# A change to a kernel

A Trainium2 kernel in raw Bass. Each change is traced through the code before it is run; then its result is given, and at the end why.

## The inputs

From the reference program:

~~~python
D_MODEL = 1024
BATCH = 1
SEQ = 256
DEPTH = 2
CHUNK = 64
N_A = DEPTH // 2
N_B = DEPTH - N_A
N_DENSE = (DEPTH + 1) // 2
N_MOE = DEPTH // 2
GMLP_CHUNK = 128
A_FFN = 6 * D_MODEL
A_HALF = A_FFN // 2
A_GROUPS = 8
A_GROUP_DIM = A_HALF // A_GROUPS
B_HEAD_DIM = 64
B_HEADS = D_MODEL // B_HEAD_DIM
Q_BLOCK = 128
D_FF = ((8 * D_MODEL // 3 + 255) // 256) * 256
N_EXPERTS = 8
TOP_K = 2
D_EXPERT = 7 * D_MODEL // 2
RMS_EPS = 1e-6
NEG_INF = -1e30
DEPTH_2 = 1
MIX_WIDTH = D_MODEL
ATT_HEADS = 8
ATT_HEAD_DIM = 64
ATT_W = ATT_HEADS * ATT_HEAD_DIM
ROPE_DIM = ATT_HEAD_DIM // 4
ROPE_THETA = 500000.0
MOBA_BLOCK = 256
MOBA_TOPK = 3
Q_BLOCK_2 = 64
MLSTM_HEADS = 4
MLSTM_QK_DIM = 64
MLSTM_V_DIM = 128
ML_QK_W = MLSTM_HEADS * MLSTM_QK_DIM
ML_V_W = MLSTM_HEADS * MLSTM_V_DIM
MLSTM_CHUNK = 64
D_FF_2 = 4 * D_MODEL
EPS = 1e-6
IN_SPLITS = (ATT_W, ATT_W, ATT_W, ML_QK_W, ML_QK_W, ML_V_W, ML_V_W, MLSTM_HEADS, MLSTM_HEADS)
_drawn_inputs = setup_inputs
def setup_inputs(seed=0):
    out = dict(first_inputs(seed))
    for name, value in second_inputs(seed + 1).items():
        if name != "x":
            out[name + "_2"] = value
    return out
def setup_inputs(seed=0):
    import zlib
    import numpy as np
    out = dict(_drawn_inputs(seed))
    spreads = {}
    factors = {'kv_norm_g': 8.0,
     'kv_b_f': 2.775,
     'k_norm_g': 2.831,
     'b_norm_g': 3.402,
     'q_norm_g': 8.0,
     'b_igate_2': 64.0,
     'g_mlstm_out_2': 66.917,
     'g_mix_post_2': 54.525,
     'g_mlp_pre_2': 55.826,
     'g_mlp_post_2': 84.64,
     'm_norm_g': 4.067}
    for name, (base, spread) in spreads.items():
        noise = np.random.default_rng([zlib.crc32(name.encode()), seed]).standard_normal(out[name].shape)
        drawn = base * np.exp(spread * noise) if base else spread * noise
        out[name] = __import__('jax').numpy.asarray(drawn.astype(out[name].dtype))
    for name, factor in factors.items():
        out[name] = (out[name] * factor).astype(out[name].dtype)
    return out
~~~

## The kernel

This version passes the check below. Parts that the changes do not touch are left out, as marked.

~~~python
from contextlib import ExitStack
import math
import numpy as np
import concourse.bass as bass
from concourse import mybir
ALU = mybir.AluOpType
ACT = mybir.ActivationFunctionType
F32 = mybir.dt.float32
I32 = mybir.dt.int32
U32 = mybir.dt.uint32
AX_X = mybir.AxisListType.X
P = 128
S = 256
NT = S // P
D = 1024
KD = D // P
BANK = 512
SLAB = KD * BANK
SLOTS = 7
EPS = 1e-6
MASKED = -1e30
A_HALF = 3072
GROUPS = 8
GDIM = A_HALF // GROUPS
GCH = GDIM // P
A_CHUNKS = A_HALF // P
D_FF = 2816
PAIR = BANK // 2
FF_SLABS = D_FF // PAIR
FF_CHUNKS = D_FF // P
HEADS = 16
HD = 64
AUG = HD + 2
KA, QA = 0, HEADS * AUG
VA, GA = 2 * HEADS * AUG, 2 * HEADS * AUG + D
ROW = GA + D
E = 8
D_EXP = 3584
UPS = D_EXP // PAIR
DOWNS = D_EXP // (4 * P)
ATT_H = 8
ML_H = 4
ML_V = 128
Q2, K2, V2, MQ, MK, MV, MO = 0, 512, 1024, 1536, 1792, 2048, 2560
PROJ = 3072
ROPE_HALF = 8
ROPE_THETA = 500000.0
# ... lines 48 to 50 left out
ORDER = [("up", 0), ("up", 1)]
for _p in range(DOWNS - 1):
    ORDER += [("up", 2 * _p + 2), ("up", 2 * _p + 3), ("down", _p)]
ORDER.append(("down", DOWNS - 1))
FILLS = len(ORDER) // SLOTS
assert len(ORDER) == UPS + DOWNS == FILLS * SLOTS
TURNS = ["route" if _g == 1 else (_g if _g == 0 else _g - 1) for _g in range(DOWNS + 1)]
TURN_OF = {what: g for g, what in enumerate(TURNS)}
class Steps:
    def __init__(self, eng, sem):
        self.eng, self.sem, self.n, self.offset = eng, sem, 0, 0
    def then(self, ins):
        ins.then_inc(self.sem, 1)
        self.n += 1
        self.eng.wait_ge(self.sem, self.offset + self.n)
def build(nc, t, out):
    with ExitStack() as ctx:
        def sb(name, shape, dt=F32):
            return ctx.enter_context(nc.sbuf_tensor(name, shape, dt))
        def sem(name):
            return ctx.enter_context(nc.semaphore(name))
        ring = sb("ring", [P, SLOTS * SLAB])
        hT_all = sb("hT_all", [P, 32 * S])
        work_all = sb("work_all", [P, NT * ROW])
        h_all = sb("h_all", [P, NT * D])
        xT_all = sb("xT_all", [P, KD * S])
        xn_all = sb("xn_all", [P, NT * D])
        ident = sb("ident", [P, P])
# ... lines 79 to 82 left out
        gains = sb("gains", [P, 74])
# ... lines 84 to 91 left out
        rounds_i = sb("rounds_i", [P, 2], I32)
# ... lines 93 to 95 left out
        G = [ctx.enter_context(nc.psum_tensor(f"G{i}", [P, BANK], F32)) for i in range(4)]
        SM = [ctx.enter_context(nc.psum_tensor(f"SM{i}", [P, BANK], F32)) for i in range(2)]
        T = [ctx.enter_context(nc.psum_tensor(f"T{i}", [P, BANK], F32)) for i in range(2)]
# ... lines 99 to 109 left out
        def slot(j):
            return ring[:, j * SLAB:(j + 1) * SLAB]
# ... lines 112 to 126 left out
        GC = {"a": 0, "f": 8, "kv": 16, "b": 24, "m": 32, "pre2": 40, "mlp2": 48, "mix": 56, "bs": 64, "kq": 72}
# ... lines 128 to 145 left out
        down_full = sem("down_full")
# ... lines 147 to 183 left out
        qg = Phase("qg", 4, [0, 1])
        bo = Phase("bo", 2, [4, 5], uses=0)
        pr = Phase("pr", PROJ // BANK, [0, 1])
        po = Phase("po", 2, [2, 3], uses=0)
        mu = Phase("mu", FF2_SLABS, [4, 5])
# ... lines 189 to 196 left out
        att1, att2, mls = Attention("att1"), Attention("att2"), Attention("mlstm")
        weights_ready = sem("mlstm_weights_ready")
        out_gate_ready = sem("out_gate_ready")
        x_slot_landed = [sem(f"expert_landed{j}") for j in range(SLOTS)]
        up_full = sem("up_full")
        up_read = sem("up_read")
        e_silu_ready = sem("e_silu_ready")
        down_used = sem("down_used")
        y_full = sem("y_full")
        y_copied = [sem("y_copied_s"), sem("y_copied_v")]
        gather_full = sem("gather_full")
        gathered = [sem("gathered_s"), sem("gathered_v")]
        scatter_full = sem("scatter_full")
        scatter_added = sem("scatter_added")
        pick_ready = sem("pick_ready")
        route_ready = sem("route_ready")
        e_turned = sem("e_turned")
        e_turned_copied = [sem("e_turned_copied_v"), sem("e_turned_copied_s")]
        y_sb = work_all[:, 0:D]
        routeT = work_all[:, 1024:1280]
        pick = work_all[:, 1280:1536].rearrange("p (c s) -> p c s", c=NT)
        route = work_all[:, 1536:1792].rearrange("p (c s) -> p c s", c=NT)
        e_silu = work_all[:, 1792:2304].rearrange("p (b n) -> p b n", b=2)
        e_hid = work_all[:, 2304:2816].rearrange("p (b n) -> p b n", b=2)
        e_hT = work_all[:, 2816:3840].rearrange("p (b n) -> p b n", b=2)
        xg = xT_all[:, 0:KD * P]
        COLS = 2 * E + 1
        logit = routing[:, 0:16].rearrange("p (c e) -> p c e", c=NT)
        top8 = routing[:, 16:32].rearrange("p (c e) -> p c e", c=NT)
# ... lines 226 to 240 left out
        b_in = t["b_w_in"][0].rearrange("(k p) n -> p k n", p=P)
        b_out = t["b_w_out"][0].rearrange("(s k p) n -> s p k n", p=P, k=4)
        m_in = t["m_w_in"][0].rearrange("e (k p) (b n) -> e p k b n", p=P, b=2)
        m_out = t["m_w_out"][0].rearrange("e (s k p) n -> e s p k n", p=P, k=4)
        w_in2 = t["w_in_2"][0].rearrange("(k p) n -> p k n", p=P)
        w_out2 = t["w_out_2"][0].rearrange("(s k p) n -> s p k n", p=P, k=4)
        w_up2 = t["w_up_2"][0].rearrange("(k p) n -> p k n", p=P)
        w_down2 = t["w_down_2"][0].rearrange("(s k p) n -> s p k n", p=P, k=4)
        def cols(j, n):
            return slot(j)[:, 0:KD * n].rearrange("p (k n) -> p k n", k=KD)
        def rows(j, k):
            return slot(j)[:, 0:k * D].rearrange("p (k n) -> p k n", k=k)
        last_scatter = sem("last_scatter")
# ... lines 254 to 260 left out
        def log_sigmoid(dve, V, steps, z, w, dst, ez_ready, ez1_ready, ln_ready, logf_ready, n, z_ready):
# ... lines 262 to 264 left out
            dve.wait_ge(z_ready, n)
            V.scalar_tensor_tensor(out=dst, in0=z, scalar=0.0, in1=w, op0=ALU.min, op1=ALU.subtract).then_inc(logf_ready, 1)
        def softplus(eng, steps, z, w, z_ready, ez_ready, ez1_ready, ln_ready, n):
            eng.wait_ge(z_ready, n)
            steps.then(nc.scalar.activation(w, z, ACT.Abs))
            nc.scalar.activation(w, w, ACT.Exp, scale=-1.0).then_inc(ez_ready, 1)
            eng.wait_ge(ez1_ready, n)
            nc.scalar.activation(w, w, ACT.Ln).then_inc(ln_ready, 1)
        def expert_hidden_free(eng, it, p):
            if p >= 2:
                eng.wait_ge(down_used, it * (DOWNS - 1) + p - 1)
            elif p == 0:
                eng.wait_ge(y_full, it * 2)
            else:
                eng.wait_ge(down_used, it * (DOWNS - 1))
        def second_head_copy(copy, mul, g, bank):
            if g < 12:
                dst = hT[0:HD, 2 * g:2 * g + 2, :]
                src = bank[0:HD, :].rearrange("p (h s) -> p h s", h=2)
                if g < 4 or g >= 10:
                    return mul(dst, src, HD ** -0.5)
                return copy(dst, src)
            return copy(hT[0:2, 2 * g:2 * g + 2, :], bank[0:2, :].rearrange("p (h s) -> p h s", h=2))
        block = ctx.enter_context(nc.Block())
        @block.sync
        def _(sp):
            def stream(ph, load, handover):
                n = len(ph.slots)
                def used(i):
                    if ph.uses:
                        done = mixed_read if ph is au else ph.full
                        sp.wait_ge(done, (i + 1) * ph.uses)
                    else:
                        sp.wait_ge(ph.used, i + 1)
                for j in range(n):
                    handover(j)
                    load(j, j, ph.slots[j])
                whole = ph.slabs // n
                if whole > 1:
                    with sp.Fori(1, whole) as i:
                        for j in range(n):
                            used(i * n + (j - n))
                            load(i * n + j, j, ph.slots[j])
                for s in range(whole * n, ph.slabs):
                    used(s - n)
                    load(s, s % n, ph.slots[s % n])
            def plain(ph, src):
                def load(s, j, at):
                    sp.dma_start(cols(at, BANK), src[:, :, bass.ds(s * BANK, BANK)]).then_inc(ph.landed[j], 16)
                return load
            def down(ph, src, k):
                def load(s, j, at):
                    sp.dma_start(rows(at, k), src[bass.ds(s, 1)].rearrange("s p k n -> p (s k) n")).then_inc(ph.landed[j], 16)
                return load
# ... lines 319 to 325 left out
            def load_pair(s, j, at):
                sp.dma_start(slot(at).rearrange("p (k b n) -> p k b n", k=KD, b=2)[:, :, 0, :],
                             f_in[:, :, bass.ds(s * PAIR, PAIR)]).then_inc(fu.landed[j], 16)
                sp.dma_start(slot(at).rearrange("p (k b n) -> p k b n", k=KD, b=2)[:, :, 1, :],
                             f_in[:, :, bass.ds(s * PAIR + D_FF, PAIR)]).then_inc(fu.landed[j], 16)
            free = lambda j: None
            stream(av, load_v, free)
            stream(au, load_u, free)
            stream(ao, down(ao, a_out, 4), free)
            stream(fu, load_pair, lambda j: sp.wait_ge(av.full, 2 * av.slabs))
            stream(fo, down(fo, f_out, 2), lambda j: sp.wait_ge(mixed_read, 2 * au.slabs))
            stream(kv, plain(kv, kv_w), lambda j: sp.wait_ge(down_full, 4))
            stream(qg, plain(qg, b_in), lambda j: sp.wait_ge(fu.full, 2 * fu.slabs))
            stream(bo, down(bo, b_out, 4), lambda j: sp.wait_ge(kv.full, 2 * kv.slabs))
            def occupant(it, n):
                kind, s = ORDER[n]
                if kind == "up":
                    sp.wait_ge(up_full, it * UPS + s + 1)
                elif s < DOWNS - 1:
                    sp.wait_ge(down_used, it * (DOWNS - 1) + s + 1)
                else:
                    sp.wait_ge(y_full, it * 2 + 2)
            def fill(e, n):
                kind, s = ORDER[n]
                j = n % SLOTS
                if kind == "up":
                    for b in range(2):
                        sp.dma_start(slot(j).rearrange("p (k b n) -> p k b n", k=KD, b=2)[:, :, b, :],
                                     m_in[bass.ds(e, 1), :, :, b, s * PAIR:(s + 1) * PAIR].rearrange("e p k n -> p (e k) n")
                                     ).then_inc(x_slot_landed[j], 16)
                else:
                    for b in range(2):
                        sp.dma_start(rows(j, 4)[:, 2 * b:2 * b + 2, :],
                                     m_out[bass.ds(e, 1), s, :, 2 * b:2 * b + 2, :].rearrange("e p k n -> p (e k) n")
                                     ).then_inc(x_slot_landed[j], 16)
            for n in range(len(ORDER)):
                if n in (0, 1):
                    sp.wait_ge(qg.full, 2 * qg.slabs)
                elif n in (2, 3):
                    sp.wait_ge(down_full, 8)
                elif n in (4, 5):
                    sp.wait_ge(down_full, 12)
                elif n >= SLOTS:
                    occupant(0, n - SLOTS)
                fill(0, n)
            def expert_loop(first, count, expert):
                with sp.Fori(0, count) as i:
                    for n in range(len(ORDER)):
                        if n < SLOTS:
                            occupant(i + (first - 1), n - SLOTS + len(ORDER))
                        else:
                            occupant(i + first, n - SLOTS)
                        fill(i + expert, n)
            expert_loop(1, E - 1, 1)
            sp.wait_ge(rounds_ready, 1)
            rounds = sp.value_load(rounds_i[0:1, 0:1], min_val=1, max_val=2)
            last = sp.value_load(rounds_i[0:1, 1:2], min_val=E - 1, max_val=2 * E - 1)
            with sp.If(rounds > 1):
                expert_loop(E, E, 0)
            def after_experts(j):
                kind, s = ORDER[len(ORDER) - SLOTS + j]
                if kind == "up":
                    sp.wait_ge(up_full, last * UPS + s + 1)
                elif s < DOWNS - 1:
                    sp.wait_ge(down_used, last * (DOWNS - 1) + s + 1)
                else:
                    sp.wait_ge(y_full, last * 2 + 2)
            stream(pr, plain(pr, w_in2), lambda j: after_experts(pr.slots[j]))
            stream(po, down(po, w_out2, 4), lambda j: after_experts(po.slots[j]))
            stream(mu, plain(mu, w_up2), lambda j: after_experts(mu.slots[j]))
            stream(md, down(md, w_down2, 4), lambda j: sp.wait_ge(pr.full, 2 * pr.slabs))
            for c in range(NT):
                sp.wait_ge(h_ready, 22 + 2 * c)
# ... lines 399 to 419 left out
        def _(act):
# ... lines 421 to 459 left out
                    def copy(bank, j=j):
                        for dst, gc in outs:
                            for k in (2 * j, 2 * j + 1):
                                src = bank[:, (k % 2) * S:(k % 2 + 1) * S]
                                if gc is None:
                                    ins = nc.scalar.copy(dst[:, k, :], src)
                                else:
                                    ins = nc.scalar.mul(dst[:, k, :], src, gains[:, gc + k:gc + k + 1])
                        return ins
# ... lines 469 to 578 left out
            act.wait_ge(gap_diff, 2)
            nc.scalar.activation(gap, gap, ACT.Exp).then_inc(gap_exp, 1)
            def gather_copy(it):
                act.wait_ge(gather_full, it * 2 + 1)
                for k in range(4):
                    ins = nc.scalar.mul(xg[:, k * P:(k + 1) * P], G[2][:, k * P:(k + 1) * P],
                                        gains[:, GC["m"] + k:GC["m"] + k + 1])
                ins.then_inc(gathered[0], 1)
            def e_turn(it, what):
                g = TURN_OF[what]
                if g % 2 == 0:
                    return
                act.wait_ge(e_turned, it * len(TURNS) + g + 1)
                if what == "route":
                    ins = nc.scalar.copy(routeT, T[1][:, 0:2 * P])
                else:
                    expert_hidden_free(act, it, what)
                    ins = nc.scalar.copy(e_hT[:, what % 2, :], T[1][:, :])
                ins.then_inc(e_turned_copied[1], 1)
            gather_copy(0)
            act.wait_ge(rounds_ready, 1)
            rounds = act.value_load(rounds_i[0:1, 0:1], min_val=1, max_val=2)
            with act.Fori(0, rounds * E) as it:
                for s in range(UPS):
                    act.wait_ge(up_full, it * UPS + s + 1)
                    act.wait_ge(up_read, it * UPS + s + 1)
                    nc.scalar.activation(e_silu[:, s % 2, :], G[s % 2][:, 0:PAIR], ACT.Silu).then_inc(e_silu_ready, 1)
                    if s == 4:
                        e_turn(it, "route")
                    if s % 2 == 0 and s >= 2:
                        e_turn(it, s // 2 - 1)
                gather_copy(it + 1)
                e_turn(it, DOWNS - 1)
                act.wait_ge(y_full, it * 2 + 1)
                act.wait_ge(scatter_full, it * 4)
                nc.scalar.copy(y_sb[:, 0:BANK], SM[0][:, :]).then_inc(y_copied[0], 1)
            base = 0
            norm(12, [(xT, GC["pre2"])], turned2, turned2_copied, base)
            act.dma_start(post_gain1, t["g_mix_post_2"].to_broadcast([P, D])).then_inc(post_landed, 16)
            base += 4
            def project(i):
                for j in range(2):
                    for c in range(NT):
                        act.wait_ge(pr.full, i * 4 + (2 * j + c + 1))
                        nc.scalar.copy(work[:, c, bass.ds(i * (2 * BANK) + j * BANK, BANK)], G[2 * j + c][:, :]
                                       ).then_inc(pr.done, 1)
# ... lines 625 to 689 left out
        def _(pe):
            def turn(tf, tc, g, blocks):
                if not isinstance(g, int) or g >= 2:
                    pe.wait_ge(tc[par(g)], half(g))
                at = 0
                for src in blocks:
                    k = src.shape[-1]
                    ins = nc.tensor.transpose(T[par(g)][0:k, at:at + P], src, ident[:, :])
                    at += P
                ins.then_inc(tf, 1)
            def par(g):
                return g % 2 if isinstance(g, int) else g.par
# ... lines 702 to 709 left out
            def norm_turns(tf, tc, base, src):
                for j in range(4):
                    turn(tf, tc, base + j, [src[:, c, k * P:(k + 1) * P] for k in (2 * j, 2 * j + 1) for c in range(NT)])
# ... lines 713 to 722 left out
            def down(ph, lhs, k_per, ready):
                n_k = ph.slabs * k_per
                for s in range(ph.slabs):
                    pe.wait_ge(ph.landed[s % 2], 16 * (s // 2 + 1))
                    w = rows(ph.slots[s % 2], k_per)
                    for kk in range(k_per):
                        k = s * k_per + kk
                        ready(k)
                        for c in range(NT):
                            for b in range(2):
                                ins = nc.tensor.matmul(G[2 * c + b][:, :], lhs(k, c), w[:, kk, b * BANK:(b + 1) * BANK],
                                                       start=(k == 0), stop=(k == n_k - 1))
                                if k == n_k - 1:
                                    ins.then_inc(down_full, 1)
                    if s < ph.slabs - 1:
                        ins.then_inc(ph.used, 1)
# ... lines 739 to 888 left out
            def gather(it):
                pe.wait_ge(pick_ready, it + 1)
                for k in range(KD):
                    for c in range(NT):
                        ins = nc.tensor.matmul(G[2 + k // 4][:, (k % 4) * P:(k % 4 + 1) * P], xn[:, c, k * P:(k + 1) * P],
                                               pick[:, c, :], start=(c == 0), stop=(c == NT - 1))
                    if k % 4 == 3:
                        ins.then_inc(gather_full, 1)
            def scatter(added, added_before, full):
                for c in range(NT):
                    for b in range(2):
                        if c:
                            pe.wait_ge(added, added_before + b + 1)
                        ins = nc.tensor.matmul(G[2 + b][:, :], routeT[:, c * P:(c + 1) * P], y_sb[:, b * BANK:(b + 1) * BANK],
                                               start=True, stop=True)
                        ins.then_inc(full, 1)
            def e_landed(it, n):
                pe.wait_ge(x_slot_landed[n % SLOTS], it * (32 * FILLS) + 32 * (n // SLOTS + 1))
            def e_turn(it, what):
                g = TURN_OF[what]
                if what == "route":
                    pe.wait_ge(route_ready, it + 1)
                    blocks = [route[:, c, :] for c in range(NT)]
                else:
                    pe.wait_ge(up_read, it * UPS + 2 * what + 4)
                    blocks = [e_hid[:, b, k * P:(k + 1) * P] for b in range(2) for k in range(2)]
                turn(e_turned, e_turned_copied, G_(it * (len(TURNS) // 2) + g // 2, g % 2), blocks)
            gather(0)
            pe.wait_ge(rounds_ready, 1)
            rounds = pe.value_load(rounds_i[0:1, 0:1], min_val=1, max_val=2)
            with pe.Fori(0, rounds * E) as it:
                for q in range(2):
                    pe.wait_ge(gathered[q], it + 1)
                for n, (kind, s) in enumerate(ORDER):
                    if kind == "up":
                        e_landed(it, n)
                        pe.wait_ge(up_read, it * UPS + s + 1)
                        w = cols(n % SLOTS, BANK)
                        for k in range(KD):
                            ins = nc.tensor.matmul(G[s % 2][:, :], xg[:, k * P:(k + 1) * P], w[:, k, :],
                                                   start=(k == 0), stop=(k == KD - 1))
                        ins.then_inc(up_full, 1)
                        if s == 1:
                            for b in range(2):
                                pe.wait_ge(y_copied[b], it + 1)
# ... lines 934 to 938 left out
                    else:
                        if s == DOWNS - 1:
                            pe.wait_ge(scatter_added, it * 4 + 4)
                            gather(it + 1)
                            e_turn(it, DOWNS - 1)
                            pe.wait_ge(e_turned_copied[1], it * (len(TURNS) // 2) + 1)
                        e_landed(it, n)
                        g = TURN_OF[s]
                        pe.wait_ge(e_turned_copied[g % 2], it * (len(TURNS) // 2) + g // 2 + 1)
                        w = rows(n % SLOTS, 4)
                        for kk in range(4):
                            for b in range(2):
                                ins = nc.tensor.matmul(SM[b][:, :], e_hT[:, s % 2, kk * P:(kk + 1) * P],
                                                       w[:, kk, b * BANK:(b + 1) * BANK],
                                                       start=(s == 0 and kk == 0), stop=(s == DOWNS - 1 and kk == 3))
                                if s == DOWNS - 1 and kk == 3:
                                    ins.then_inc(y_full, 1)
                        if s < DOWNS - 1:
                            ins.then_inc(down_used, 1)
            for b in range(2):
                pe.wait_ge(y_copied[b], rounds * E + 1)
                pe.wait_ge(gathered[b], rounds * E + 1)
            scatter(h_ready, 12, last_scatter)
            tf, tc = turned2, turned2_copied
            base = 0
            pe.wait_ge(e_turned_copied[0], rounds * (E * len(TURNS) // 2))
            pe.wait_ge(xn_ready, 10)
            norm_turns(tf, tc, base, xn)
            base += 4
# ... lines 968 to 1031 left out
        def _(dve):
            V = nc.vector
# ... lines 1034 to 1041 left out
                    def copy(bank, j=j):
                        for dst, gc in outs:
                            for k in (2 * j, 2 * j + 1):
                                src = bank[:, (k % 2) * S:(k % 2 + 1) * S]
                                if gc is None:
                                    ins = V.tensor_copy(dst[:, k, :], src)
                                else:
                                    ins = V.tensor_scalar(dst[:, k, :], src, gains[:, gc + k:gc + k + 1], None, ALU.mult)
                        return ins
# ... lines 1051 to 1255 left out
            steps.then(V.tensor_scalar(roundsf, roundsf, float(E), -1.0, ALU.mult, ALU.add))
            V.tensor_copy(rounds_i[:, 1:2], roundsf).then_inc(rounds_ready, 1)
            def make_pick(it):
                for c in range(NT):
                    ins = V.tensor_scalar(pick[:, c, :], iota[:, :], rank[:, c, bass.ds(it, 1)], None, ALU.is_equal)
                ins.then_inc(pick_ready, 1)
            def make_route(it):
                for c in range(NT):
                    ins = V.tensor_scalar(route[:, c, :], iota[:, :], rank[:, c, bass.ds(it, 1)],
                                          gate[:, c, bass.ds(it, 1)], ALU.is_equal, ALU.mult)
                ins.then_inc(route_ready, 1)
            def gather_copy(it):
                dve.wait_ge(gather_full, it * 2 + 2)
                for k in range(4, KD):
                    ins = V.tensor_scalar(xg[:, k * P:(k + 1) * P], G[3][:, (k - 4) * P:(k - 3) * P],
                                          gains[:, GC["m"] + k:GC["m"] + k + 1], None, ALU.mult)
                ins.then_inc(gathered[1], 1)
            def e_turn(it, p):
                g = TURN_OF[p]
                if g % 2:
                    return
                dve.wait_ge(e_turned, it * len(TURNS) + g + 1)
                expert_hidden_free(dve, it, p)
                V.tensor_copy(e_hT[:, p % 2, :], T[0][:, :]).then_inc(e_turned_copied[0], 1)
            make_pick(0)
            gather_copy(0)
            dve.wait_ge(rounds_ready, 1)
            rounds = dve.value_load(rounds_i[0:1, 0:1], min_val=1, max_val=2)
            V.memset(tmp8, 0.0).then_inc(up_read, 2)
            with dve.Fori(0, rounds * E) as it:
                make_route(it)
                for s in range(UPS):
                    dve.wait_ge(e_silu_ready, it * UPS + s + 1)
                    if s >= 2:
                        dve.wait_ge(e_turned, it * len(TURNS) + TURN_OF[s // 2 - 1] + 1)
                    else:
                        dve.wait_ge(e_turned, it * len(TURNS))
                    V.tensor_tensor(e_hid[:, s % 2, :], e_silu[:, s % 2, :], G[s % 2][:, PAIR:2 * PAIR], ALU.mult
                                    ).then_inc(up_read, 1)
                    if s == 1:
                        for c in range(NT):
# ... lines 1297 to 1301 left out
                        make_pick(it + 1)
                    if s % 2 == 0 and s >= 2:
                        e_turn(it, s // 2 - 1)
                gather_copy(it + 1)
                e_turn(it, DOWNS - 1)
                dve.wait_ge(y_full, it * 2 + 2)
                dve.wait_ge(scatter_full, it * 4 + 4)
                V.tensor_copy(y_sb[:, BANK:2 * BANK], SM[1][:, :]).then_inc(y_copied[1], 1)
            for c in range(NT):
                for b in range(2):
# ... lines 1312 to 1363 left out
            for c in range(NT):
                B = xn[:, 1, 616 + ML_H * c:616 + ML_H * (c + 1)].rearrange("p (h e) -> p h e", e=1)
# ... lines 1366 to 1454 left out
_INS = ["x", "a_norm_g", "a_w_in", "a_v_norm_g", "a_w_spatial", "a_b_spatial", "a_w_out", "f_norm_g", "f_w_in",
# ... lines 1456 to 1458 left out
def kernel(**inputs):
# ... lines 1460 to 1463 left out
    for name in _INS:
        a = np.ascontiguousarray(inputs[name])
        arrays[f"in_{name}_dram"] = a
        args[name] = nc.dram_tensor(f"in_{name}_dram", a.shape, mybir.dt.from_np(a.dtype), kind="ExternalInput").ap()
    out = nc.dram_tensor("out_0_dram", (1, S, D), F32, kind="ExternalOutput").ap()
# ... lines 1469 to 1472 left out
~~~

## The check

Each version is built for the chip and then run in the instruction-level simulator with its race detector on. The run must end, and the outputs must be finite and agree with the reference within bounds. A version can fail by a data race, a semaphore race, a deadlock, NaN or inf, wrong values, a read of memory that it has not written, or a refusal by the build. The simulator fills memory that was never written with NaN and refuses most reads of bytes that still belong to an earlier tile. The race detector takes semaphore waits and drains, with what follows from them, as order. Queue order serves between TensorE's matmuls and transposes, except in the row-tile case below; on another engine it does not order a compute instruction's write after an earlier compute instruction's read, whatever the distance. It also counts as data races, when nothing orders them, two engines on one PSUM bank and 32-partition quadrant, reads included; two matmuls from different row tiles of one tiling mode into one bank and quadrant; and two Pool instructions in which different Q7 cores both read or both write the same 16 partitions, the cores being counted from each operand's start partition. A wait on an engine's compute instruction covers its earlier compute instructions. Most reads of SBUF or PSUM bytes last written under another tensor's name are refused, padding included.

## Change 1, to the kernel above

~~~diff
--- before.py
+++ after.py
@@ -8,6 +8,7 @@
 F32 = mybir.dt.float32
 I32 = mybir.dt.int32
 U32 = mybir.dt.uint32
+F32R = mybir.dt.float32r
 AX_X = mybir.AxisListType.X
 P = 128
 S = 256
@@ -52,8 +53,13 @@
 for _p in range(DOWNS - 1):
     ORDER += [("up", 2 * _p + 2), ("up", 2 * _p + 3), ("down", _p)]
 ORDER.append(("down", DOWNS - 1))
-FILLS = len(ORDER) // SLOTS
-assert len(ORDER) == UPS + DOWNS == FILLS * SLOTS
+UNIT = SLAB // 2
+UNITS = 2 * len(ORDER)
+RAW_E = 7
+HI_AT = [7, 12, 13, 8, 9, 10]
+HI_E = len(HI_AT)
+LEAD = 2
+assert len(ORDER) == UPS + DOWNS and UNITS % RAW_E == 0 and UNITS % HI_E == 0
 TURNS = ["route" if _g == 1 else (_g if _g == 0 else _g - 1) for _g in range(DOWNS + 1)]
 TURN_OF = {what: g for g, what in enumerate(TURNS)}
 class Steps:
@@ -69,9 +75,17 @@
             return ctx.enter_context(nc.sbuf_tensor(name, shape, dt))
         def sem(name):
             return ctx.enter_context(nc.semaphore(name))
-        ring = sb("ring", [P, SLOTS * SLAB])
+        arena_at = -(-nc.sbuf_base // 32) * 32
+        ctx.enter_context(nc.sbuf_tensor("arena", [P, SLOTS * SLAB + NT * ROW + 8], F32))
+        def place(cols, at, name, dt):
+            return nc.alloc_sbuf_tensor_at(name, [P, cols], dt, offset=arena_at + 4 * at)
+        ring = place(SLOTS * SLAB, 0, "ring", F32)
+        e_arrived = place(RAW_E * UNIT, 0, "e_arrived", F32)
+        e_low = place(RAW_E * UNIT, 0, "e_low", F32R)
+        e_high = place(2 * SLOTS * UNIT - RAW_E * UNIT, RAW_E * UNIT, "e_high", F32R)
+        work_all = place(NT * ROW, SLOTS * SLAB, "work_all", F32)
+        work_r = place(NT * ROW, SLOTS * SLAB, "work_r", F32R)
         hT_all = sb("hT_all", [P, 32 * S])
-        work_all = sb("work_all", [P, NT * ROW])
         h_all = sb("h_all", [P, NT * D])
         xT_all = sb("xT_all", [P, KD * S])
         xn_all = sb("xn_all", [P, NT * D])
@@ -197,7 +211,10 @@
         att1, att2, mls = Attention("att1"), Attention("att2"), Attention("mlstm")
         weights_ready = sem("mlstm_weights_ready")
         out_gate_ready = sem("out_gate_ready")
-        x_slot_landed = [sem(f"expert_landed{j}") for j in range(SLOTS)]
+        e_landed = [sem(f"expert_landed{j}") for j in range(RAW_E)]
+        e_hi = sem("expert_hi")
+        e_lo = sem("expert_lo")
+        up_half_used = sem("up_half_used")
         up_full = sem("up_full")
         up_read = sem("up_read")
         e_silu_ready = sem("e_silu_ready")
@@ -211,15 +228,18 @@
         pick_ready = sem("pick_ready")
         route_ready = sem("route_ready")
         e_turned = sem("e_turned")
-        e_turned_copied = [sem("e_turned_copied_v"), sem("e_turned_copied_s")]
+        e_turned_hi = sem("e_turned_hi")
+        e_turned_lo = sem("e_turned_lo")
         y_sb = work_all[:, 0:D]
         routeT = work_all[:, 1024:1280]
         pick = work_all[:, 1280:1536].rearrange("p (c s) -> p c s", c=NT)
         route = work_all[:, 1536:1792].rearrange("p (c s) -> p c s", c=NT)
         e_silu = work_all[:, 1792:2304].rearrange("p (b n) -> p b n", b=2)
         e_hid = work_all[:, 2304:2816].rearrange("p (b n) -> p b n", b=2)
-        e_hT = work_all[:, 2816:3840].rearrange("p (b n) -> p b n", b=2)
-        xg = xT_all[:, 0:KD * P]
+        e_hT_hi = work_r[:, 2816:3840].rearrange("p (b n) -> p b n", b=2)
+        e_hT_lo = work_r[:, 3840:4864].rearrange("p (b n) -> p b n", b=2)
+        xg_hi = work_r[:, 4864:4864 + KD * P]
+        xg_lo = work_r[:, 5888:5888 + KD * P]
         COLS = 2 * E + 1
         logit = routing[:, 0:16].rearrange("p (c e) -> p c e", c=NT)
         top8 = routing[:, 16:32].rearrange("p (c e) -> p c e", c=NT)
@@ -241,7 +261,7 @@
         b_in = t["b_w_in"][0].rearrange("(k p) n -> p k n", p=P)
         b_out = t["b_w_out"][0].rearrange("(s k p) n -> s p k n", p=P, k=4)
         m_in = t["m_w_in"][0].rearrange("e (k p) (b n) -> e p k b n", p=P, b=2)
-        m_out = t["m_w_out"][0].rearrange("e (s k p) n -> e s p k n", p=P, k=4)
+        m_out = t["m_w_out"][0].rearrange("e (s k p) n -> e s p k n", p=P, k=2)
         w_in2 = t["w_in_2"][0].rearrange("(k p) n -> p k n", p=P)
         w_out2 = t["w_out_2"][0].rearrange("(s k p) n -> s p k n", p=P, k=4)
         w_up2 = t["w_up_2"][0].rearrange("(k p) n -> p k n", p=P)
@@ -270,13 +290,38 @@
             nc.scalar.activation(w, w, ACT.Exp, scale=-1.0).then_inc(ez_ready, 1)
             eng.wait_ge(ez1_ready, n)
             nc.scalar.activation(w, w, ACT.Ln).then_inc(ln_ready, 1)
+        def e_consumed(eng, it, n):
+            kind, s = ORDER[n // 2]
+            if kind == "up":
+                eng.wait_ge(up_full if n % 2 else up_half_used, it * UPS + (s + 1))
+            elif n < UNITS - 1:
+                eng.wait_ge(down_used, it * (2 * DOWNS - 1) + (2 * s + n % 2 + 1))
+            else:
+                eng.wait_ge(y_full, it * 2 + 2)
+        def e_raw(n, memory):
+            return memory[:, (n % RAW_E) * UNIT:(n % RAW_E + 1) * UNIT]
+        def e_hi_unit(n):
+            at = HI_AT[n % HI_E] - RAW_E
+            return e_high[:, at * UNIT:(at + 1) * UNIT]
+        def e_make_hi(act, it, n):
+            act.wait_ge(e_landed[n % RAW_E], it * (32 * (UNITS // RAW_E)) + 32 * (n // RAW_E + 1))
+            if n >= HI_E:
+                e_consumed(act, it, n - HI_E)
+            elif n >= LEAD:
+                act.wait_ge(down_used, it * (2 * DOWNS - 1))
+                act.wait_ge(y_full, it * 2)
+            nc.scalar.copy(e_hi_unit(n), e_raw(n, e_arrived)).then_inc(e_hi, 1)
+        def e_make_lo(dve, it, n):
+            dve.wait_ge(e_hi, it * UNITS + (n + 1))
+            nc.vector.tensor_tensor(e_raw(n, e_low), e_raw(n, e_arrived), e_hi_unit(n).bitcast(F32), ALU.subtract
+                                    ).then_inc(e_lo, 1)
         def expert_hidden_free(eng, it, p):
             if p >= 2:
-                eng.wait_ge(down_used, it * (DOWNS - 1) + p - 1)
+                eng.wait_ge(down_used, it * (2 * DOWNS - 1) + 2 * (p - 1))
             elif p == 0:
                 eng.wait_ge(y_full, it * 2)
             else:
-                eng.wait_ge(down_used, it * (DOWNS - 1))
+                eng.wait_ge(down_used, it * (2 * DOWNS - 1))
         def second_head_copy(copy, mul, g, bank):
             if g < 12:
                 dst = hT[0:HD, 2 * g:2 * g + 2, :]
@@ -337,62 +382,54 @@
             stream(kv, plain(kv, kv_w), lambda j: sp.wait_ge(down_full, 4))
             stream(qg, plain(qg, b_in), lambda j: sp.wait_ge(fu.full, 2 * fu.slabs))
             stream(bo, down(bo, b_out, 4), lambda j: sp.wait_ge(kv.full, 2 * kv.slabs))
-            def occupant(it, n):
-                kind, s = ORDER[n]
-                if kind == "up":
-                    sp.wait_ge(up_full, it * UPS + s + 1)
-                elif s < DOWNS - 1:
-                    sp.wait_ge(down_used, it * (DOWNS - 1) + s + 1)
+            def fill(e, n):
+                kind, s = ORDER[n // 2]
+                half = n % 2
+                at = e_raw(n, e_arrived)
+                for b in range(2):
+                    if kind == "up":
+                        sp.dma_start(at.rearrange("p (k b n) -> p k b n", k=4, b=2)[:, :, b, :],
+                                     m_in[bass.ds(e, 1), :, 4 * half:4 * half + 4, b, s * PAIR:(s + 1) * PAIR
+                                          ].rearrange("e p k n -> p (e k) n")).then_inc(e_landed[n % RAW_E], 16)
+                    else:
+                        sp.dma_start(at.rearrange("p (k n) -> p k n", k=2)[:, b:b + 1, :],
+                                     m_out[bass.ds(e, 1), 2 * s + half, :, b:b + 1, :].rearrange("e p k n -> p (e k) n")
+                                     ).then_inc(e_landed[n % RAW_E], 16)
+            for n in range(UNITS):
+                if n < 4:
+                    sp.wait_ge(qg.full, 2 * qg.slabs)
+                elif n < RAW_E:
+                    sp.wait_ge(down_full, 8)
                 else:
-                    sp.wait_ge(y_full, it * 2 + 2)
-            def fill(e, n):
-                kind, s = ORDER[n]
-                j = n % SLOTS
-                if kind == "up":
-                    for b in range(2):
-                        sp.dma_start(slot(j).rearrange("p (k b n) -> p k b n", k=KD, b=2)[:, :, b, :],
-                                     m_in[bass.ds(e, 1), :, :, b, s * PAIR:(s + 1) * PAIR].rearrange("e p k n -> p (e k) n")
-                                     ).then_inc(x_slot_landed[j], 16)
-                else:
-                    for b in range(2):
-                        sp.dma_start(rows(j, 4)[:, 2 * b:2 * b + 2, :],
-                                     m_out[bass.ds(e, 1), s, :, 2 * b:2 * b + 2, :].rearrange("e p k n -> p (e k) n")
-                                     ).then_inc(x_slot_landed[j], 16)
-            for n in range(len(ORDER)):
-                if n in (0, 1):
-                    sp.wait_ge(qg.full, 2 * qg.slabs)
-                elif n in (2, 3):
-                    sp.wait_ge(down_full, 8)
-                elif n in (4, 5):
-                    sp.wait_ge(down_full, 12)
-                elif n >= SLOTS:
-                    occupant(0, n - SLOTS)
+                    e_consumed(sp, 0, n - RAW_E)
                 fill(0, n)
-            def expert_loop(first, count, expert):
+            def expert_loop(before, count, expert):
                 with sp.Fori(0, count) as i:
-                    for n in range(len(ORDER)):
-                        if n < SLOTS:
-                            occupant(i + (first - 1), n - SLOTS + len(ORDER))
+                    for n in range(UNITS):
+                        if n < RAW_E:
+                            e_consumed(sp, i + before, n - RAW_E + UNITS)
                         else:
-                            occupant(i + first, n - SLOTS)
+                            e_consumed(sp, i + (before + 1), n - RAW_E)
                         fill(i + expert, n)
-            expert_loop(1, E - 1, 1)
+            expert_loop(0, E - 1, 1)
             sp.wait_ge(rounds_ready, 1)
-            rounds = sp.value_load(rounds_i[0:1, 0:1], min_val=1, max_val=2)
             last = sp.value_load(rounds_i[0:1, 1:2], min_val=E - 1, max_val=2 * E - 1)
-            with sp.If(rounds > 1):
-                expert_loop(E, E, 0)
+            with sp.If(last > E - 1):
+                expert_loop(E - 1, E, 0)
+            for n in range(LEAD):
+                e_consumed(sp, last, n - RAW_E + UNITS)
+                for b in range(2):
+                    sp.dma_start(e_raw(n, e_arrived)[:, b:b + 1], t["b_igate_2"][0:1, 0:1].to_broadcast([P, 1])
+                                 ).then_inc(e_landed[n], 16)
             def after_experts(j):
-                kind, s = ORDER[len(ORDER) - SLOTS + j]
-                if kind == "up":
-                    sp.wait_ge(up_full, last * UPS + s + 1)
-                elif s < DOWNS - 1:
-                    sp.wait_ge(down_used, last * (DOWNS - 1) + s + 1)
-                else:
-                    sp.wait_ge(y_full, last * 2 + 2)
+                if j == 0:
+                    sp.wait_ge(e_lo, last * UNITS + (UNITS + LEAD))
+                e_consumed(sp, last, UNITS - RAW_E + 2 * j + 1 if j < 3 else UNITS - 1)
+                if j >= 3:
+                    sp.wait_ge(e_lo, last * UNITS + (UNITS + LEAD))
             stream(pr, plain(pr, w_in2), lambda j: after_experts(pr.slots[j]))
-            stream(po, down(po, w_out2, 4), lambda j: after_experts(po.slots[j]))
-            stream(mu, plain(mu, w_up2), lambda j: after_experts(mu.slots[j]))
+            stream(po, down(po, w_out2, 4), lambda j: after_experts(3))
+            stream(mu, plain(mu, w_up2), lambda j: after_experts(3))
             stream(md, down(md, w_down2, 4), lambda j: sp.wait_ge(pr.full, 2 * pr.slabs))
             for c in range(NT):
                 sp.wait_ge(h_ready, 22 + 2 * c)
@@ -579,36 +616,41 @@
             act.wait_ge(gap_diff, 2)
             nc.scalar.activation(gap, gap, ACT.Exp).then_inc(gap_exp, 1)
             def gather_copy(it):
-                act.wait_ge(gather_full, it * 2 + 1)
-                for k in range(4):
-                    ins = nc.scalar.mul(xg[:, k * P:(k + 1) * P], G[2][:, k * P:(k + 1) * P],
-                                        gains[:, GC["m"] + k:GC["m"] + k + 1])
+                for half in range(2):
+                    act.wait_ge(gather_full, it * 2 + (half + 1))
+                    for k in range(4 * half, 4 * half + 4):
+                        ins = nc.scalar.mul(xg_hi[:, k * P:(k + 1) * P], G[2 + half][:, (k % 4) * P:(k % 4 + 1) * P],
+                                            gains[:, GC["m"] + k:GC["m"] + k + 1])
                 ins.then_inc(gathered[0], 1)
             def e_turn(it, what):
                 g = TURN_OF[what]
-                if g % 2 == 0:
-                    return
                 act.wait_ge(e_turned, it * len(TURNS) + g + 1)
                 if what == "route":
                     ins = nc.scalar.copy(routeT, T[1][:, 0:2 * P])
                 else:
                     expert_hidden_free(act, it, what)
-                    ins = nc.scalar.copy(e_hT[:, what % 2, :], T[1][:, :])
-                ins.then_inc(e_turned_copied[1], 1)
+                    ins = nc.scalar.copy(e_hT_hi[:, what % 2, :], T[g % 2][:, :])
+                ins.then_inc(e_turned_hi, 1)
+            for n in range(LEAD):
+                e_make_hi(act, 0, n)
             gather_copy(0)
             act.wait_ge(rounds_ready, 1)
             rounds = act.value_load(rounds_i[0:1, 0:1], min_val=1, max_val=2)
             with act.Fori(0, rounds * E) as it:
-                for s in range(UPS):
-                    act.wait_ge(up_full, it * UPS + s + 1)
-                    act.wait_ge(up_read, it * UPS + s + 1)
-                    nc.scalar.activation(e_silu[:, s % 2, :], G[s % 2][:, 0:PAIR], ACT.Silu).then_inc(e_silu_ready, 1)
-                    if s == 4:
-                        e_turn(it, "route")
-                    if s % 2 == 0 and s >= 2:
-                        e_turn(it, s // 2 - 1)
-                gather_copy(it + 1)
-                e_turn(it, DOWNS - 1)
+                for m, (kind, s) in enumerate(ORDER):
+                    if m == len(ORDER) - 1:
+                        gather_copy(it + 1)
+                        e_turn(it, DOWNS - 1)
+                    for n in (2 * m + LEAD, 2 * m + LEAD + 1):
+                        e_make_hi(act, it, n)
+                    if kind == "up":
+                        act.wait_ge(up_full, it * UPS + s + 1)
+                        act.wait_ge(up_read, it * UPS + s + 1)
+                        nc.scalar.activation(e_silu[:, s % 2, :], G[s % 2][:, 0:PAIR], ACT.Silu).then_inc(e_silu_ready, 1)
+                        if s == 4:
+                            e_turn(it, "route")
+                        if s % 2 == 0 and s >= 2:
+                            e_turn(it, s // 2 - 1)
                 act.wait_ge(y_full, it * 2 + 1)
                 act.wait_ge(scatter_full, it * 4)
                 nc.scalar.copy(y_sb[:, 0:BANK], SM[0][:, :]).then_inc(y_copied[0], 1)
@@ -902,8 +944,6 @@
                         ins = nc.tensor.matmul(G[2 + b][:, :], routeT[:, c * P:(c + 1) * P], y_sb[:, b * BANK:(b + 1) * BANK],
                                                start=True, stop=True)
                         ins.then_inc(full, 1)
-            def e_landed(it, n):
-                pe.wait_ge(x_slot_landed[n % SLOTS], it * (32 * FILLS) + 32 * (n // SLOTS + 1))
             def e_turn(it, what):
                 g = TURN_OF[what]
                 if what == "route":
@@ -912,22 +952,35 @@
                 else:
                     pe.wait_ge(up_read, it * UPS + 2 * what + 4)
                     blocks = [e_hid[:, b, k * P:(k + 1) * P] for b in range(2) for k in range(2)]
-                turn(e_turned, e_turned_copied, G_(it * (len(TURNS) // 2) + g // 2, g % 2), blocks)
+                if g == 3:
+                    pe.wait_ge(e_turned_hi, it * len(TURNS) + 2)
+                else:
+                    pe.wait_ge(e_turned_lo, it * DOWNS + (0 if g < 2 else 1 if g == 2 else g - 2))
+                for n, src in enumerate(blocks):
+                    ins = nc.tensor.transpose(T[g % 2][:, n * P:(n + 1) * P], src, ident[:, :])
+                ins.then_inc(e_turned, 1)
+            def three_products(bank, x_hi, x_lo, w_hi, w_lo, start, stop):
+                nc.tensor.matmul(bank, x_hi, w_hi, start=start, stop=False)
+                nc.tensor.matmul(bank, x_hi, w_lo, start=False, stop=False)
+                return nc.tensor.matmul(bank, x_lo, w_hi, start=False, stop=stop)
             gather(0)
             pe.wait_ge(rounds_ready, 1)
             rounds = pe.value_load(rounds_i[0:1, 0:1], min_val=1, max_val=2)
             with pe.Fori(0, rounds * E) as it:
                 for q in range(2):
                     pe.wait_ge(gathered[q], it + 1)
-                for n, (kind, s) in enumerate(ORDER):
+                for m, (kind, s) in enumerate(ORDER):
                     if kind == "up":
-                        e_landed(it, n)
                         pe.wait_ge(up_read, it * UPS + s + 1)
-                        w = cols(n % SLOTS, BANK)
-                        for k in range(KD):
-                            ins = nc.tensor.matmul(G[s % 2][:, :], xg[:, k * P:(k + 1) * P], w[:, k, :],
-                                                   start=(k == 0), stop=(k == KD - 1))
-                        ins.then_inc(up_full, 1)
+                        for part in range(2):
+                            n = 2 * m + part
+                            pe.wait_ge(e_lo, it * UNITS + (n + 1))
+                            for kk in range(4):
+                                k = 4 * part + kk
+                                at = slice(kk * BANK, (kk + 1) * BANK)
+                                ins = three_products(G[s % 2][:, :], xg_hi[:, k * P:(k + 1) * P], xg_lo[:, k * P:(k + 1) * P],
+                                                     e_hi_unit(n)[:, at], e_raw(n, e_low)[:, at], k == 0, k == KD - 1)
+                            ins.then_inc(up_full if part else up_half_used, 1)
                         if s == 1:
                             for b in range(2):
                                 pe.wait_ge(y_copied[b], it + 1)
@@ -941,27 +994,30 @@
                             pe.wait_ge(scatter_added, it * 4 + 4)
                             gather(it + 1)
                             e_turn(it, DOWNS - 1)
-                            pe.wait_ge(e_turned_copied[1], it * (len(TURNS) // 2) + 1)
-                        e_landed(it, n)
-                        g = TURN_OF[s]
-                        pe.wait_ge(e_turned_copied[g % 2], it * (len(TURNS) // 2) + g // 2 + 1)
-                        w = rows(n % SLOTS, 4)
-                        for kk in range(4):
-                            for b in range(2):
-                                ins = nc.tensor.matmul(SM[b][:, :], e_hT[:, s % 2, kk * P:(kk + 1) * P],
-                                                       w[:, kk, b * BANK:(b + 1) * BANK],
-                                                       start=(s == 0 and kk == 0), stop=(s == DOWNS - 1 and kk == 3))
-                                if s == DOWNS - 1 and kk == 3:
-                                    ins.then_inc(y_full, 1)
-                        if s < DOWNS - 1:
-                            ins.then_inc(down_used, 1)
+                            pe.wait_ge(e_turned_hi, it * len(TURNS) + (TURN_OF["route"] + 1))
+                        pe.wait_ge(e_turned_lo, it * DOWNS + (s + 1))
+                        for part in range(2):
+                            n = 2 * m + part
+                            final = s == DOWNS - 1 and part == 1
+                            pe.wait_ge(e_lo, it * UNITS + (n + 1))
+                            for kk in range(2):
+                                k = 2 * part + kk
+                                for b in range(2):
+                                    at = slice(kk * D + b * BANK, kk * D + (b + 1) * BANK)
+                                    ins = three_products(SM[b][:, :], e_hT_hi[:, s % 2, k * P:(k + 1) * P],
+                                                         e_hT_lo[:, s % 2, k * P:(k + 1) * P], e_hi_unit(n)[:, at],
+                                                         e_raw(n, e_low)[:, at], s == 0 and k == 0, final and kk == 1)
+                                    if final and kk == 1:
+                                        ins.then_inc(y_full, 1)
+                            if not final:
+                                ins.then_inc(down_used, 1)
             for b in range(2):
                 pe.wait_ge(y_copied[b], rounds * E + 1)
                 pe.wait_ge(gathered[b], rounds * E + 1)
             scatter(h_ready, 12, last_scatter)
             tf, tc = turned2, turned2_copied
             base = 0
-            pe.wait_ge(e_turned_copied[0], rounds * (E * len(TURNS) // 2))
+            pe.wait_ge(e_turned_lo, rounds * (E * DOWNS))
             pe.wait_ge(xn_ready, 10)
             norm_turns(tf, tc, base, xn)
             base += 4
@@ -1265,26 +1321,35 @@
                                           gate[:, c, bass.ds(it, 1)], ALU.is_equal, ALU.mult)
                 ins.then_inc(route_ready, 1)
             def gather_copy(it):
-                dve.wait_ge(gather_full, it * 2 + 2)
-                for k in range(4, KD):
-                    ins = V.tensor_scalar(xg[:, k * P:(k + 1) * P], G[3][:, (k - 4) * P:(k - 3) * P],
-                                          gains[:, GC["m"] + k:GC["m"] + k + 1], None, ALU.mult)
+                dve.wait_ge(gathered[0], it + 1)
+                for k in range(KD):
+                    ins = V.scalar_tensor_tensor(out=xg_lo[:, k * P:(k + 1) * P], in0=G[2 + k // 4][:, (k % 4) * P:(k % 4 + 1) * P],
+                                                 scalar=gains[:, GC["m"] + k:GC["m"] + k + 1],
+                                                 in1=xg_hi[:, k * P:(k + 1) * P].bitcast(F32), op0=ALU.mult, op1=ALU.subtract)
                 ins.then_inc(gathered[1], 1)
             def e_turn(it, p):
                 g = TURN_OF[p]
-                if g % 2:
-                    return
-                dve.wait_ge(e_turned, it * len(TURNS) + g + 1)
+                dve.wait_ge(e_turned_hi, it * len(TURNS) + g + 1)
                 expert_hidden_free(dve, it, p)
-                V.tensor_copy(e_hT[:, p % 2, :], T[0][:, :]).then_inc(e_turned_copied[0], 1)
+                V.tensor_tensor(e_hT_lo[:, p % 2, :], T[g % 2][:, :], e_hT_hi[:, p % 2, :].bitcast(F32), ALU.subtract
+                                ).then_inc(e_turned_lo, 1)
             make_pick(0)
+            for n in range(LEAD):
+                e_make_lo(dve, 0, n)
             gather_copy(0)
             dve.wait_ge(rounds_ready, 1)
             rounds = dve.value_load(rounds_i[0:1, 0:1], min_val=1, max_val=2)
             V.memset(tmp8, 0.0).then_inc(up_read, 2)
             with dve.Fori(0, rounds * E) as it:
                 make_route(it)
-                for s in range(UPS):
+                for m, (kind, s) in enumerate(ORDER):
+                    if m == len(ORDER) - 1:
+                        gather_copy(it + 1)
+                        e_turn(it, DOWNS - 1)
+                    for n in (2 * m + LEAD, 2 * m + LEAD + 1):
+                        e_make_lo(dve, it, n)
+                    if kind == "down":
+                        continue
                     dve.wait_ge(e_silu_ready, it * UPS + s + 1)
                     if s >= 2:
                         dve.wait_ge(e_turned, it * len(TURNS) + TURN_OF[s // 2 - 1] + 1)
@@ -1302,8 +1367,6 @@
                         make_pick(it + 1)
                     if s % 2 == 0 and s >= 2:
                         e_turn(it, s // 2 - 1)
-                gather_copy(it + 1)
-                e_turn(it, DOWNS - 1)
                 dve.wait_ge(y_full, it * 2 + 2)
                 dve.wait_ge(scatter_full, it * 4 + 4)
                 V.tensor_copy(y_sb[:, BANK:2 * BANK], SM[1][:, :]).then_inc(y_copied[1], 1)
~~~

### Trace

1. The hunks in order.
- Constants: F32R, UNIT, UNITS, RAW_E, HI_AT, HI_E and LEAD replace FILLS.
- Memory: an arena carries `ring`, `e_arrived`, `e_low`, `e_high`, `work_all` and `work_r` by offset.
- Semaphores: `e_landed`, `e_hi`, `e_lo`, `up_half_used`, `e_turned_hi`, `e_turned_lo`.
- Views: `e_hT_hi/lo` and `xg_hi/lo` in `work_r`; `m_out` split with k=2.
- Helpers: `e_consumed`, `e_raw`, `e_hi_unit`, `e_make_hi`, `e_make_lo`; `expert_hidden_free` recounted.
- Sync: fills per half slab, two dummy loads after the last expert, new `after_experts`.
- Act: gather, turn and main loop make the high parts.
- PE: `three_products` over G and SM, new turn waits, a new tail wait.
- DVE: low parts, residual gathers and turns, loop over ORDER.

2. Sizes. UPS = 14, DOWNS = 7, ORDER has 21 entries, UNIT = 2048 floats, UNITS = 42. 42 % 7 and 42 % 6 are both 0. The ring is 14 units. `e_arrived` and `e_low` both cover units 0 to 6; `e_high` covers 7 to 13. HI_AT minus 7 gives 0, 5, 6, 1, 2, 3, all inside. ROW = 4160, so `work_all` has 8320 columns; `xg_lo` ends at 6912. `xT_all` is no longer used for xg. The arena replaces two buffers of the same total plus 8 floats, so space barely grows.

3. First fills. Units 0 to 3 (slots 0, 1) wait `qg.full`, units 4 to 6 (slots 2, 3) wait `down_full` 8, as those slots did before. The dropped `down_full` 12 guarded slots 4 and 5. Do Act's writes to units 8 to 10 come too early? They run at n = 3 to 5 inside the loop, behind `gather_copy(0)`, which waits `gather_full`; PE incremented it after its earlier `bo` matmuls, in order on PE. That closes it. Units 7 and 12 are written before `gather_copy(0)`, but after `act.wait_ge(gap_diff, 2)`, which belongs to the routing that follows the b block; the lines of that chain are left out.

4. Ring reuse. A raw unit n is refilled after `e_consumed` of n − 7. PE consumes only after `e_lo`, so Act's and DVE's reads are covered too. At n < 7 the wait is for n + 35 of the previous expert: n = 6 asks for 41, giving `y_full` it*2 + 2. A high unit n >= 6 waits for n − 6; n = 2 to 5 wait `down_used` it*13 and `y_full` it*2, which cover 38 to 41 of the previous expert. down_used makes 6*2 + 1 = 13 per expert, matching 2*DOWNS − 1.

5. Do the lead units deadlock? At m = 20, Act handles n = 42 and 43, waiting for consumption of 36 and 37 (up 13) and for arrival of the next expert's units 0 and 1, whose fills need 35 and 36. All lie before PE's m = 20. PE needs `e_lo` for 40 and 41, made at m = 19. Act and DVE run `gather_copy` and the last turn before 42. No cycle.

6. Turns and banks. Eight turns per expert: seven hidden plus route. PE's g = 2 waits one low part (g = 0), g = 3 waits `e_turned_hi` 2, g = 4 waits low 2 (g = 2), g = 7 waits low 5 (g = 5). g = 0 and 1 wait it*7. Each covers the last reader of its T bank. Act reads T first, and DVE waits `e_turned_hi` before reading the same bank. In `gather_copy` DVE waits `gathered[0]`, so the two never meet in G[2] or G[3]. The next PE writers pass both `gathered` waits.

7. Operands. Act and DVE write F32R into SBUF, and PE multiplies F32R by F32R. DVE's residual takes one PSUM input and one SBUF input, within the one-PSUM-input limit the Trainium skill's PSUM page gives. hi*hi + hi*lo + lo*hi drops only lo*lo, so wrong values are not expected. `start` is true only on the first product of each bank's group, and each SM bank holds one group.

8. Names. `e_make_lo` reads `e_raw(n, e_arrived)` after the DMA wrote it under that name, and writes the same bytes under `e_low`. PE reads `e_low`. The next full DMA returns the bytes to `e_arrived`. In a middle expert, n = 42 is a whole 2048-column fill by two DMAs: for "up" the b halves together cover all k and n. Good. `bitcast(F32)` of `e_hi_unit` and `e_hT_hi` stays in the tensor that Act wrote.

9. What do n = 42 and 43 read on the last expert? No further fill exists there. SP instead runs `for n in range(LEAD)`, waits `e_consumed(sp, last, n - RAW_E + UNITS)`, and issues two DMAs into `e_raw(n, e_arrived)[:, b:b + 1]`, one column each. Together they write columns 0 and 1 of 2048. They add 32 to `e_landed[n]`, so the count 192*last + 224 is met and Act proceeds.

10. Act then executes `nc.scalar.copy(e_hi_unit(n), e_raw(n, e_arrived))` over all 2048 columns. For n = 42 the raw slot is 0; its last real occupant was unit 35, whose last write was DVE's subtraction into `e_raw(35, e_low)`. Columns 2 to 2047 therefore still carry the name `e_low`, while Act reads them as `e_arrived`. Could another write intervene? `stream(pr, ...)` comes later and waits `e_lo` last*42 + 44, which needs this very copy; it also writes under `ring`. Nothing else writes the slot. Slot 1 is the same with unit 36. The check refuses most reads of bytes last written under another tensor's name.

11. Is the result used? PE never waits for e_lo 43 or 44 to consume the units, so the values are harmless, and the stale bytes are finite. The refusal concerns the read, not the value. The read occurs on every schedule, since Act's Fori always reaches m = 20 of the last expert, with one round or two.

12. Post-expert reuse. `pr` waits `e_lo` for the dummies; `po` and `mu` wait `y_full` and the same count. `pe.wait_ge(e_turned_lo, rounds * (E * DOWNS))` matches seven per expert. No race is found.

13. Weighing: ordering, counts and banks close in the printed lines. The remaining fault is the dummy lead of the last expert: two columns refreshed, 2048 read across the name change. It is certain on every schedule, so the forecast is a refused read of bytes that belong to another tensor. The doubt left is whether aliased names at a fixed address are tracked so finely.

Verdict before the run: it reads memory that it has not written, or goes out of bounds (chance of passing: 24 in 100).

### Result

The version read memory that it had not written, or went out of bounds.

~~~text
RuntimeError: Attempt to read data for sbuf tensor e_arrived_50 (id: 8) accessed memory that's potentially conflicting with
  - e_low_51 (line 81, 
~~~

## Trying a fix

Step 10 found this fault: `e_arrived_50` is the name under which Act reads slots 0 and 1 for units 42 and 43, and `e_low_51` names columns 2 to 2047. The message is cut after `line 81,`. The repair tried here writes whole units as `e_arrived`.

~~~diff
--- before.py
+++ after.py
@@ -419,7 +419,5 @@
             for n in range(LEAD):
                 e_consumed(sp, last, n - RAW_E + UNITS)
-                for b in range(2):
-                    sp.dma_start(e_raw(n, e_arrived)[:, b:b + 1], t["b_igate_2"][0:1, 0:1].to_broadcast([P, 1])
-                                 ).then_inc(e_landed[n], 16)
+                fill(0, n)
             def after_experts(j):
                 if j == 0:
~~~

`fill(0, n)` writes all 2048 columns of the lead slots under `e_arrived`, with finite weights, and still adds 32 to `e_landed[n]`. The `e_consumed` wait before it and the `e_lo` wait before `stream(pr, ...)` still order the slot's neighbours. No space or count changes. The risk is a second fault that this one hid, such as the float32r products exceeding the bounds or an aliased read in lines left out; a pass is more likely than not. Chance of passing: 77 in 100.

The patched version passed the check.

The pass confirms that whole loads of both lead units remove the refused read. It shows nothing of a chip, where the patched version was not run. The patch cures the fault that the check reports, a read whose values no output uses: all 2048 columns of each unit are loaded before Act reads them, with the same 32 per unit and the same waits. Whole loads are one repair, not the only one that the rule allows: in the last expert alone, Act and DVE could instead touch only the two refreshed columns. It gives up only the small dummy transfers: four DMAs now bring weights of expert 0 that no matmul uses. Nothing else of the change is lost.

## Why change 1 failed

The deciding rule is the check's: most reads of bytes last written under another tensor's name are refused. Only the checker objects. On a chip the columns outside the two refreshed ones were ordered leftovers, and in the last expert PE's waits stop at `e_lo` = last*42 + 42, so no matmul uses units 42 and 43. A chip run was not made. The kernel before the change had one name, `ring`, for this memory, and no lead units.

The trace in hindsight. The forecast was right. Steps 9 and 10 decided it, and they hold. The result settles the doubt in step 13, whether aliased names at a fixed address are tracked that finely: they are. Step 7's count of one PSUM and one SBUF input holds for the residuals of the gather and the turns, but not for `e_make_lo`, which takes both inputs from SBUF; the limit is kept there too. Step 3's ordering of the `bo` matmuls and of units 7 and 12 rests on left-out lines; the patched version, which keeps those lines, passed the check. Recounted: 42 units, 192 per expert on each `e_landed` semaphore, 13 `down_used` per expert, eight turns.

To carry over. When one memory is aliased under several tensor names and a prefetch runs past the last iteration, check that the dummy load rewrites, under the name being read, every column that the reader touches, and does not merely satisfy the semaphore count.
